# A change to a kernel

A Trainium2 kernel in raw Bass. Each change is traced through the code before it is run; then its result is given, and at the end why.

## The inputs

From the reference program:

~~~python
D_MODEL = 1024
BATCH = 1
SEQ = 1024
DEPTH = 2
GRID_W = 64
CTX_LEN = 256
ROPE_BASE = 10000.0
A_HEADS = 4
A_DQK = D_MODEL // (8 * A_HEADS)
A_DV = 2 * A_DQK
A_WIDTH = A_HEADS * A_DV
A_QK = A_HEADS * 2 * A_DQK
Q_BLOCK = 128
B_HEADS = 4
B_DK = D_MODEL // (4 * B_HEADS)
B_DV = D_MODEL // (4 * B_HEADS)
B_WIDTH = B_HEADS * B_DV
B_QK = B_HEADS * B_DK
RET_CHUNK = 128
RET_LOG_GAMMA = tuple(math.log(1.0 - 2.0 ** (-5 - h)) for h in range(B_HEADS))
C_GROUPS = 4
C_WIDTH = D_MODEL // 4
C_GW = C_WIDTH // C_GROUPS
POOL_WINDOWS = (2, 4, 8, 16)
D_WIDTH = D_MODEL // 4
CONV_K = 31
MIX_WIDTH = A_WIDTH + B_WIDTH + C_WIDTH + D_WIDTH
D_FF = ((8 * D_MODEL + 3 * 256 - 1) // (3 * 256)) * 256
COL_SIZES = (A_QK, A_WIDTH, B_QK, B_WIDTH, A_QK, B_QK, B_WIDTH, B_WIDTH, C_WIDTH, 2 * D_WIDTH)
CTX_COLS = A_QK + A_WIDTH + B_QK + B_WIDTH
IN_COLS = sum(COL_SIZES)
kernel_name = 'hybrid_diffusion_parallel_groups'
_drawn_inputs = setup_inputs
def setup_inputs(seed: int = 0) -> dict:
    key = jax.random.key(seed)
    ks = jax.random.split(key, 28)
    L, D = DEPTH, D_MODEL
    def nrm(k, shape, s):
        return jax.random.normal(k, shape, jnp.float32) * s
    def gain(k, shape):
        return 1.0 + 0.1 * jax.random.normal(k, shape, jnp.float32)
    return {
        'x': nrm(ks[0], (BATCH, SEQ, D), 1.0),
        'c': nrm(ks[1], (BATCH, D), 1.0),
        'ctx': nrm(ks[2], (BATCH, CTX_LEN, D), 1.0),
        'c_ctx': nrm(ks[3], (D,), 1.0),
        'w_ada': nrm(ks[4], (L, D, 6 * D), 0.5 * D ** -0.5),
        'b_ada': nrm(ks[5], (L, 6 * D), 0.02),
        'g_pre_mix': gain(ks[6], (L, D)),
        'g_post_mix': gain(ks[7], (L, D)),
        'g_pre_ffn': gain(ks[8], (L, D)),
        'g_post_ffn': gain(ks[9], (L, D)),
        'w_in': nrm(ks[10], (L, D, IN_COLS), D ** -0.5),
        'w_out': nrm(ks[11], (L, MIX_WIDTH, D), MIX_WIDTH ** -0.5),
        'lam_q1': nrm(ks[12], (L, A_DQK), 0.1),
        'lam_k1': nrm(ks[13], (L, A_DQK), 0.1),
        'lam_q2': nrm(ks[14], (L, A_DQK), 0.1),
        'lam_k2': nrm(ks[15], (L, A_DQK), 0.1),
        'g_subln': gain(ks[16], (L, A_DV)),
        'w_pool': nrm(ks[17], (L, C_GROUPS, C_GW, C_GW), C_GW ** -0.5),
        's_pool': 0.5 + 0.1 * jax.random.normal(ks[18], (L, C_WIDTH), jnp.float32),
        'conv_w': nrm(ks[19], (L, CONV_K, 1, D_WIDTH), CONV_K ** -0.5),
        'conv_b': nrm(ks[20], (L, D_WIDTH), 0.02),
        'conv_ln_g': gain(ks[21], (L, D_WIDTH)),
        'conv_ln_b': nrm(ks[22], (L, D_WIDTH), 0.02),
        'w_conv_out': nrm(ks[23], (L, D_WIDTH, D_WIDTH), D_WIDTH ** -0.5),
        'w_ffn_gate': nrm(ks[24], (L, D, D_FF), D ** -0.5),
        'w_ffn_up': nrm(ks[25], (L, D, D_FF), D ** -0.5),
        'w_ffn_down': nrm(ks[26], (L, D_FF, D), D_FF ** -0.5),
    }
def setup_inputs(seed=0):
    import zlib
    import numpy as np
    out = dict(_drawn_inputs(seed))
    spreads = {}
    factors = {'lam_q1': 26.857,
     'lam_k1': 5.361,
     'lam_q2': 8.0,
     'lam_k2': 200.0,
     'conv_b': 8.0,
     'conv_ln_g': 2.724,
     'conv_ln_b': 35.899,
     'g_subln': 3.816,
     's_pool': 3.522}
    for name, (base, spread) in spreads.items():
        noise = np.random.default_rng([zlib.crc32(name.encode()), seed]).standard_normal(out[name].shape)
        drawn = base * np.exp(spread * noise) if base else spread * noise
        out[name] = jnp.asarray(drawn.astype(out[name].dtype))
    for name, factor in factors.items():
        out[name] = (out[name] * factor).astype(out[name].dtype)
    return out
~~~

## The kernel

This version passes the check below. Parts that the changes do not touch are left out, as marked.

~~~python
import math
from contextlib import ExitStack
import numpy as np
import concourse.bass as bass
from concourse import mybir
ALU = mybir.AluOpType
ACT = mybir.ActivationFunctionType
AX = mybir.AxisListType
F32 = mybir.dt.float32
F16 = mybir.dt.float16
P = 128
D = 1024
# ... lines 13 to 22 left out
HA, DQ, DV = 4, 32, 64
# ... lines 24 to 27 left out
WS, XS = 64.0, 16.0
UNS = 1.0 / (WS * XS)
H, U, G, Y = 0, 8, 16, 24
# ... lines 31 to 34 left out
SCORE = DQ ** -0.5 / (XS * XS)
# ... lines 36 to 70 left out
class Chain:
    def __init__(self, eng, s):
        self.eng, self.s, self.base, self.k = eng, s, 0, 0
    def link(self, ins):
        ins.then_inc(self.s, 1)
        self.k += 1
        self.eng.wait_ge(self.s, self.base + self.k)
    def mark(self, ins):
        ins.then_inc(self.s, 1)
        self.k += 1
        return self.k
    def reach(self, k):
        self.eng.wait_ge(self.s, self.base + k)
    def enter(self, r, per):
        self.outer = self.base + self.k
        self.base, self.k = self.outer + r * per, 0
    def leave(self, n, per):
        assert self.k == per, (self.k, per)
        self.base, self.k = self.outer + n * per, 0
def build(nc, a, out):
    with ExitStack() as ctx:
        def sb(name, shape, dt=F32):
            return ctx.enter_context(nc.sbuf_tensor(name, shape, dt))
        def sem(name):
            return ctx.enter_context(nc.semaphore(name))
# ... lines 96 to 111 left out
        lamv = tiny[:, 8:24]
# ... lines 113 to 116 left out
        nbias = tiny[:, 8:12].rearrange("p (b c) -> p b c", b=2)
        den = tiny[:, 12:16].rearrange("p (b c) -> p b c", b=2)
        beta = tiny[:, 24:26]
        st8 = sb("st8", [P, 4, 8])
        rec, rinv = st8[:, 3, 0:8].rearrange("p (h c) -> p h c", c=2), st8[:, 2, 4:8]
# ... lines 122 to 165 left out
        P1 = [R[:, U + i, :] for i in range(2)]
        P2 = [R[:, U + 2 + i, :] for i in range(2)]
        Wt = [R[:, U + 4 + i, :] for i in range(2)]
        wtb = [R[:, row, c0:c0 + w] for row, c0, w in ((U + 6, 0, 512), (U + 6, 512, 512), (U + 6, 1024, 256), (U + 7, 768, 512))]
        AO = R[:, U + 7, 0:768].rearrange("p (i h e) -> p i h e", i=3, h=HA)
        halfsum = tiny[:, 44:44 + DV]
        csil = cpad[:, 0:2 * KD].rearrange("p (k s) -> p k s", s=2)
        pick = tiny[:, 44 + DV:46 + DV]
        ada_rows = SW[:, 512:640]
        pv_head, o_cols = PS[:, 7, 0:P], PS[:, 7, 256:512]
        headT = SW[:, 0:512].rearrange("p (h c) -> p h c", h=HA)
        cross = rtab[:, 0:8]
        wend = rtab[:, 8:16]
        g128 = rtab[:, 16:18]
        PAIRS = KD // 2
        PER_LAYER = dict(
            cd_tab=64, pads_zero=1, glu=2, conv=TAPS * 4, pooled=2, pool_ps=6, pool_hi=6, pool_done=6,
            mean_ps=1, centered=2, cd_sq=2, var_ps=1, ln_root=1, zed=2, zed_tanh=2, silu=2, pw_ps=6, pw_hi=6, pw_done=6,
            b_tab=32, gate_tanh=4, roped_ps=12, roped=12, d_tab=16,
            states_zero=1, tr_ps=NTILE, v_tok=NTILE, k_tok=NTILE, vw=NTILE, vw_fwd=NTILE, kv_ps=NTILE, state=NTILE - 1, kv_fwd=NTILE - 1,
            state_fwd=NTILE - 1,
            sc_ps=NTILE, masked=NTILE, y_ps=NTILE, y_mid=NTILE, y_root=NTILE, y_norm=NTILE,
            yt_ps=NTILE, yb_sum=NTILE, yb_hi=NTILE, yb_done=NTILE,
            a_tab=32, stk_tab=16, swapped=16 * 4 * (P // 16), cosed=12, rot=12, rot_hi=12, rot_lo=12, stk_ps=48, stk_act=36, stk_dve=12,
            a_ps=8, a_out=8, vt_ps=NTILE, vt_done=NTILE, g_tanh=2 * FPARTS[0], ffn_hi=2 * FPARTS[0], ffn_lo=2 * FPARTS[0],
            t_sum=4 * PAIRS, t_hi=4 * PAIRS, t_lo=4 * PAIRS,
            s_sum=4 * (NF - FPARTS[0]), s_hi=7 * (NF - FPARTS[0]), s_lo=7 * (NF - FPARTS[0]), s_done=7 * (NF - FPARTS[0]),
            s_first=NF - FPARTS[0], s_read=7 * (NF - FPARTS[0]), s_tanh=2 * (NF - FPARTS[0]),
            s_prod=3 * (NF - FPARTS[0]), s_half=2 * (NF - FPARTS[0]), s_low=2 * (NF - FPARTS[0]))
        S = {n: sem(n) for n in
             ("consts smalls b_ada csil c_tanh lam_dots lam_exp ada_used ada_rows ada_done pick vec_ready small_const w_hi w_lo units "
              "slot_free act_own dve_own pool_own h_in out_done y_sq_ready y_sq_used h_sq_ready h_sq_used sumsq mean_sq root diag spread inv u_scaled u_hi u_done h_rows h_saved h_back "
              "o_ps o_sum o_var o_pow o_norm ot_ps ot_hi ot_done").split()}
        S |= {n: sem(n) for n in PER_LAYER}
        gu_landed = [sem(f"gu_landed{j}") for j in range(2)]
        ada_landed = [sem(f"ada_landed{i}") for i in range(KD)]
# ... lines 202 to 208 stand in the diff
        def arow(i):
            return R[:, H + i, :]
        def arow16(i, c0, c1):
            return R16[:, H + i, c0:c1]
        def swap_row(i):
            return R[:, (H + 6, H + 7, U, U + 1)[i], :]
        TILE_TURNS = 3
        TAIL = 2
        def a_units(l):
            return [(v, 0 if v >= 20 else first_tok(l)) for v in (18, 19, 20, 21)]
        def a_chunks(l):
            return [(v, c0, c1, c0 == tr, c1 == TOK) for v, tr in a_units(l) for c0, c1 in spans(tr)]
        def a_turns(l):
            n = TILE_TURNS * (NTILE - first_tok(l) // P)
            steps = [(c, k, c1 - c0) for c, (_, c0, c1, _, _) in enumerate(a_chunks(l)) for k in range(KD) if c and c < len(a_chunks(l)) - TAIL]
            total, cum, turns = sum(w for _, _, w in steps), 0, [[] for _ in range(n)]
            for c, k, w in steps:
                turns[min(n - 1, cum * n // total)].append((c, k))
                cum += w
            return turns
        def a_done(l):
            return {c: x for x, turn in enumerate(a_turns(l)) for c, k in turn if k == KD - 1}
        def a_inner(l, c):
            return sum(not last for _, _, _, _, last in a_chunks(l)[:c])
        def a_out_at(l, n, turn):
            end = lambda n, turn: TILE_TURNS * n + (2 * turn - 1)
            before = end(n, 0) if turn else end(n - 1, 1)
            return [c for c, x in sorted(a_done(l).items()) if before < x <= end(n, turn)]
        def a_tile(l, v):
            c = next(c for c, (w, _, _, _, last) in enumerate(a_chunks(l)) if w == v and last)
# ... lines 239 to 307 left out
        def s_base(l, q, per):
            return per * (l * (NF - FPARTS[0]) + sum(FPARTS[1:q]))
# ... lines 310 to 316 left out
        def s_free(nf, t):
            before = [x for x in range(t) if s_slot(nf, x) == s_slot(nf, t)]
            return before[-1] if before else None
# ... lines 320 to 330 left out
        def ffn_passes(l):
            out_, done = [], 0
            for q, nf in enumerate(FPARTS):
                for h, (a0, a1) in enumerate(halves(l) if q == 0 else [(first_tok(l), TOK)]):
                    out_.append((q, nf, h, a0, a1, done))
                    done += nf
# ... lines 337 to 355 left out
        def tiles_before(l, run):
            return l * NTILE + (CT if run == "l" and not first_tok(l) else 0)
        def heads_before(l, run, name):
            total = 0
            for x in range(l + 1):
                for kind, _, nt, nk in attend_runs(x):
                    if (x, kind) == (l, run):
                        return total
                    per = {"scores": 2, "exps": 2, "wt_ps": len(key_groups(nk)), "wt": len(key_groups(nk)),
                           "pv": len(key_groups(nk))}.get(name, 1)
                    total += HA * nt * per
        def key_groups(nk):
            return [(g, min(4, nk - g)) for g in range(0, nk, 4)]
# ... lines 369 to 372 left out
        def back(r, h, n):
            return (r, h - n) if h >= n else (r - 1, HA + h - n)
# ... lines 375 to 388 left out
        def ada_step(l, run, h):
            return ADA_STEPS[l].get(h, ()) if run == "l" else ()
        ffn_ring = [T[:, :], X[:, 0:1024]]
        def pairs(eng, n, body, start=0):
            for i in range(2 * start):
                body(i, i, 0)
            if n > 2 * start + 2:
                with eng.Fori(start, n // 2 - 1) as r:
# ... lines 397 to 401 left out
        def _(sp):
# ... lines 403 to 422 left out
            def stream(u0, n, K, src, then=None):
# ... lines 424 to 430 left out
                with sp.Fori(start, n // 2) as r:
# ... lines 432 to 437 left out
            for l in range(LAYERS):
# ... lines 439 to 490 left out
                with sp.Fori(0, LAT // P) as r:
# ... lines 492 to 554 left out
        def _(pe):
            mm = nc.tensor.matmul
            def gemm_unit(u, j, K, row0, t0, rows_from=None, t1=TOK, half_of=None, ready=("u_done", 1), into=None):
                into = j if into is None else into
                pe.wait_ge(S["w_lo"], u + 1)
                if not (isinstance(u, int) and u < 2):
# ... lines 561 to 612 left out
            def gemm(u0, n, K, row0, t0, then=lambda i, j, r: None, rows_from=None, t1=TOK, half_of=None, first_unit=None):
                def body(i, j, r):
                    first = isinstance(i, int) and i == 0
# ... lines 616 to 673 left out
            def ffn_modulation(i, j, turn):
                if not (isinstance(i, int) and i == 0):
# ... lines 676 to 678 left out
            def strassen(l, q, nf):
                u = unit0(l, "down", q)
                done, read = s_base(l, q, 7), s_base(l, q, 7)
                pe.wait_ge(S["t_lo"], at("t_lo", l + 1))
                for t in range(7 * nf):
                    p, b = divmod(t, 7)
                    tokens = PRODUCTS[b]
                    pe.wait_ge(S["s_lo"], done + t + 1)
# ... lines 687 to 696 left out
                    for k in range(PAIRS):
                        for x, (w, part) in enumerate(((whi, 0), (whi, 1), (wlo, 0))):
                            for o, n, cols in pieces(l):
                                if isinstance(tokens, str):
# ... lines 701 to 711 left out
            def attend(l, run, t_first, nt, nk):
                s, before = (lambda n: S[n]), (lambda n: heads_before(l, run, n))
                groups = key_groups(nk)
                NG, keys, done = len(groups), nk * P, tiles_before(l, run)
                def scores(r, h, c, shape=None):
                    n = 4 * r + h
                    if not (isinstance(r, int) and n == 0):
                        pe.wait_ge(s("exps"), 2 * n + (c - 1) + before("exps"))
                    if shape is not None:
                        modulation_end(*shape)
                    for k0 in range(0, keys, 512):
                        k1 = min(k0 + 512, keys)
                        if c and k0 == 1024 and not (isinstance(r, int) and n < 2):
                            pe.wait_ge(s("wt"), NG * n - NG + before("wt"))
                        last = mm(slot(c)[:, k0:k1], Qst[:, 2 * h + c, bass.ds((t_first + r) * P, P)],
                                  Kst[:, 2 * h + c, k0:k1], start=True, stop=True)
                    last.then_inc(s("scores"), 1)
                def turn(r, h, p):
                    n = 4 * r + h
                    k0, m = groups[p]
                    if p == 0:
                        pe.wait_ge(s("w"), n + 1 + before("w"))
                    if p == 2:
                        pe.wait_ge(s("exps"), (2 * n + 4 if not (isinstance(r, int) and n == 4 * nt - 1) else 2 * n + 2) + before("exps"))
                    elif not (isinstance(r, int) and n == 0 and p == 0):
                        pe.wait_ge(s("wt"), NG * n + p + before("wt"))
                    o = turned(p, m * P)
                    for i in range(m):
                        last = nc.tensor.transpose(o[:, i * P:(i + 1) * P],
                                                   Wt[h % 2][:, (k0 + i) * P:(k0 + i + 1) * P], ident[:, :])
                    last.then_inc(s("wt_ps"), 1)
                def values(r, h, p):
                    n = 4 * r + h
                    k0, m = groups[p]
                    pe.wait_ge(s("wt"), NG * n + (p + 1) + before("wt"))
                    for i in range(m):
                        k, b = k0 + i, DV * ((k0 + i) % 2)
                        last = mm(pv_head[b:b + DV, :], vtok[:, k, h * DV:(h + 1) * DV],
                                  WTb(h, p)[:, i * P:(i + 1) * P], start=(k < 2), stop=(k >= nk - 2))
                    last.then_inc(s("pv"), 1)
                def token_major(r):
                    pe.wait_ge(s("pv_out"), 4 * r + HA + before("pv_out"))
                    for h in range(HA):
                        last = mm(o_cols[:, h * DV:(h + 1) * DV], headT[:, h, :], halfsum, start=True, stop=True)
                    last.then_inc(S["o_ps"], 1)
                def modulation(r, h):
                    for i in ada_step(l, run, h):
# ... lines 759 to 761 left out
                def modulation_end(r, h):
                    for i in ada_step(l, run, h):
                        ada_final(ADA_PER[l] * r + (ada0(l) + i), PSF[:, bass.ds(2 * ADA_PER[l] * r + (ADA_COL + 2 * i), 2)])
                def turn_out(r):
                    pe.wait_ge(S["o_norm"], r + (done + 1))
# ... lines 767 to 771 left out
                def tile(r, first=False, last=False):
                    for h in range(HA):
                        two = h >= 2 or not first
                        if two:
                            for p in range(1, NG):
                                turn(*back(r, h, 2), p)
                        scores(r, h, 1)
                        early = h < 2 and not first
                        if early:
                            pe.wait_ge(s("pv_out"), 4 * r + (h - 2) + before("pv_out"))
# ... lines 782 to 784 left out
                        if h == 3 and not first:
                            pe.wait_ge(s("pv_out"), 4 * r + 1 + before("pv_out"))
# ... lines 787 to 789 left out
                        if h < HA - 1 or not last:
                            scores(*((r, h + 1) if h < HA - 1 else (r + 1, 0)), 0, back(r, h, 1) if h or not first else None)
                        else:
                            pe.wait_ge(s("exps"), 8 * nt - 1 + before("exps"))
                            modulation_end(r, h - 1)
                        if h > 2 or not first:
                            pe.wait_ge(s("pv_out"), 4 * r + (h - 2) + before("pv_out"))
                        if h == 2 and not first:
                            pe.wait_ge(S["o_sum"], r + done)
                        if h == 3 and not first:
                            pe.wait_ge(S["ot_done"], r + done)
                        if not early:
                            modulation(r, h)
                        if two:
                            for p in range(NG):
                                values(*back(r, h, 2), p)
                scores(0, 0, 0)
                tile(0, first=True)
                if nt > 2:
                    with pe.Fori(1, nt - 1) as r:
                        tile(r)
                tile(nt - 1, last=True)
                modulation_end(nt - 1, HA - 1)
                for h in (HA - 2, HA - 1):
                    if h == HA - 1:
                        turn(nt - 1, h, 0)
                    for p in range(1, NG):
                        turn(nt - 1, h, p)
                    pe.wait_ge(s("pv_out"), 4 * nt - HA + h + before("pv_out"))
                    for p in range(NG):
# ... lines 820 to 840 left out
            for l in range(LAYERS):
# ... lines 842 to 1030 left out
                for run, t_first, nt, nk in attend_runs(l):
                    attend(l, run, t_first, nt, nk)
                    pe.wait_ge(S["ot_done"], tiles_before(l, run) + nt)
# ... lines 1034 to 1040 left out
                for q, nf, h, a0, a1, done in ffn_passes(l):
# ... lines 1042 to 1079 left out
        def _(act):
            A = nc.scalar.activation
            own = Chain(act, S["act_own"])
            def hi_part(v, j, K):
                act.wait_ge(w_landed[j], 8 * v + (16 - 8 * j))
                if not (isinstance(v, int) and v < 2):
# ... lines 1086 to 1103 left out
            def strassen(l, q, nf):
                done, read, prod, low = s_base(l, q, 7), s_base(l, q, 7), s_base(l, q, 3), s_base(l, q, 2)
# ... lines 1106 to 1115 left out
                for t in range(7 * nf):
# ... lines 1117 to 1120 left out
                    if t == 7 * nf - 1:
                        act.wait_ge(S["s_done"], done + 7 * nf - 2)
                        u = unit0(l, "down", q)
                        hi_part(u, 0, UK[u])
                    if b == 0:
# ... lines 1126 to 1128 left out
                        act.wait_ge(S["s_done"], done + t + 1)
# ... lines 1130 to 1141 left out
            def units(u0, n, evac, after=None, ahead=None):
                def body(i, j, r):
                    nxt = u0 + i + 1
                    if isinstance(i, int) and i == n - 1 and after is not None:
                        after()
                    elif isinstance(i, int):
# ... lines 1148 to 1151 left out
                    if ahead and not (isinstance(i, int) and i == 0):
# ... lines 1153 to 1195 left out
            def attend(l, run, t_first, nt, nk):
                s, before = (lambda n: S[n]), (lambda n: heads_before(l, run, n))
                groups = key_groups(nk)
                NG, keys, done = len(groups), nk * P, tiles_before(l, run)
                def exps(r, h, c):
                    n = 4 * r + h
                    if c:
                        act.wait_ge(s("maxed"), n + 1 + before("maxed"))
                        own.link(A(nbias[:, h % 2, c:c + 1], smax[:, h % 2, c:c + 1], ACT.Copy, scale=-SCORE))
                    else:
                        act.wait_ge(s("nbias"), n + 1 + before("nbias"))
                    if not (isinstance(r, int) and n < 2):
                        act.wait_ge(s("w"), n - 1 + before("w"))
                    A((P1, P2)[c][h % 2][:, 0:keys], slot(c)[:, 0:keys], ACT.Exp, scale=SCORE,
                      bias=nbias[:, h % 2, c:c + 1], accum_out=den[:, h % 2, c:c + 1]).then_inc(s("exps"), 1)
                def wt_copy(r, h, p):
                    n = 4 * r + h
                    w = groups[p][1] * P
                    act.wait_ge(s("wt_ps"), NG * n + (p + 1) + before("wt_ps"))
                    if p or not (isinstance(r, int) and n < 2):
                        if not (isinstance(r, int) and n == 0):
                            act.wait_ge(s("pv"), (NG * n + (p + 1 - (NG if p else 2 * NG))) + before("pv"))
                    A(WTb(h, p)[:, 0:w], turned(p, w), ACT.Copy).then_inc(s("wt"), 1)
                def pv_copy(r, h):
                    headed(r, h)
                    if not (isinstance(r, int) and r == 0):
                        act.wait_ge(S["o_ps"], r + done)
                    A(headT[:, h, :], pv_head, ACT.Copy).then_inc(s("pv_out"), 1)
                def out_hi(r):
                    act.wait_ge(S["ot_ps"], r + (done + 1))
                    A(hlr(Y, 2, 0, (t_first + r) * P, P), o_cols.rearrange("p (j t) -> p j t", j=2),
                      ACT.Copy, scale=sm(l, "g_sub")).then_inc(S["ot_hi"], 1)
                def headed(r, h):
                    act.wait_ge(s("pv"), NG * (4 * r + h + 1) + before("pv"))
                def modulation_rows(r, h):
                    for i in ada_step(l, run, h):
                        ada_out(ADA_PER[l] * r + (ada0(l) + i), PS[:, 7, P:2 * P])
                def tile(r, first=False):
                    for h in range(HA):
# ... lines 1235 to 1240 left out
                        if h >= 2 or not first:
                            for p in range(1, NG):
                                wt_copy(*back(r, h, 2), p)
                        exps(r, h, 0)
# ... lines 1245 to 1248 left out
                        exps(r, h, 1)
                per = HA
                tile(0, first=True)
                with act.Fori(1, nt) as r:
                    own.enter(r - 1, per)
                    tile(r)
                own.leave(nt - 1, per)
                headed(nt - 1, 1)
                modulation_rows(nt - 1, HA - 1)
                pv_copy(nt - 1, 1)
                for p in range(1, NG):
                    wt_copy(nt - 1, HA - 2, p)
                pv_copy(nt - 1, 2)
                for p in range(NG):
                    wt_copy(nt - 1, HA - 1, p)
# ... lines 1264 to 1270 left out
            A(lamv[:, 4:8], lamv[:, 0:4], ACT.Exp).then_inc(S["lam_exp"], 1)
# ... lines 1272 to 1287 left out
            for l in range(LAYERS):
# ... lines 1289 to 1319 left out
                def a_chunk_out(c):
# ... lines 1321 to 1325 left out
                    A(arow(v - 16)[:, c0:c1], PS[:, a_bank(c), 0:c1 - c0], ACT.Copy, scale=UNS * XS
# ... lines 1327 to 1329 left out
                def a_row(v, into):
                    act.wait_ge(S["units"], u0 + v + 1)
                    tr = 0 if v < 18 else t0
                    A(arow(v - 16)[:, tr:TOK], slot(into, tr), ACT.Copy, scale=UNS * XS).then_inc(S["slot_free"], 1)
# ... lines 1334 to 1350 left out
                for e in range(2):
                    for c, (c0, c1) in enumerate(sp0):
                        n = e * len(sp0) + c
                        act.wait_ge(S["pw_ps"], at("pw_ps", l) + n + 1)
                        A(hl(Y + 6 + e, 0, c0, c1), PS[:, n, 0:c1 - c0], ACT.Copy,
                          scale=XS * 0.5).then_inc(S["pw_hi"], 1)
# ... lines 1357 to 1377 left out
                def gated_hi(n):
                    t = n + tq
                    act.wait_ge(S["yb_sum"], at("yb_sum", l) + n + 1)
                    A(hlr(Y + 2, 2, 0, t * P, P), R[:, G + 6:G + 8, t * P:(t + 1) * P], ACT.Copy,
                      scale=XS * 0.5 * UNS).then_inc(S["yb_hi"], 1)
                for n in range(NTILE - tq):
# ... lines 1384 to 1391 left out
                    own.link(last)
# ... lines 1393 to 1415 left out
                for run, t_first, nt, nk in attend_runs(l):
                    attend(l, run, t_first, nt, nk)
# ... lines 1418 to 1439 left out
                for q, nf, h, a0, a1, done in ffn_passes(l):
                    def ffn_evac(i, j, r):
# ... lines 1442 to 1444 left out
                        else:
                            act.wait_ge(S["slot_free"], i + (unit0(l, "gu", q, h) + 1))
                            A(hlr(G + r, 1, 0, a0, a1 - a0) if isinstance(r, int) else
# ... lines 1448 to 1506 left out
        def _(dve):
            TS, TT, STT = nc.vector.tensor_scalar, nc.vector.tensor_tensor, nc.vector.scalar_tensor_tensor
            RED = nc.vector.tensor_reduce
            own = Chain(dve, S["dve_own"])
            def lo_part(v, j, K):
                dve.wait_ge(S["w_hi"], v + 1)
                STT(wlo[:, j, 0:K, :], stage[:, j, 0:K, :], WS, whi[:, j, 0:K, :],
                    ALU.mult, ALU.subtract).then_inc(S["w_lo"], 1)
            def block_lo(l, q, nf, t):
# ... lines 1516 to 1523 left out
                STT(wlo[:, j, k0:k0 + PAIRS, :], w, -WS if b == 4 else WS, whi[:, j, k0:k0 + PAIRS, :],
                    ALU.mult, ALU.subtract).then_inc(S["s_lo"], 1)
            def strassen(l, q, nf):
                done, read, prod, low = s_base(l, q, 7), s_base(l, q, 7), s_base(l, q, 3), s_base(l, q, 2)
                def gather(t, dst, src, after):
                    p, b = divmod(t, 7)
                    dve.wait_ge(S["s_done"], done + t + 1)
# ... lines 1531 to 1537 left out
                def gated(p, n):
                    dve.wait_ge(S["s_tanh"], low + 2 * p + 1 + n)
                    last = STT(s_temp(l, 4 + n), s_temp(l, 4 + n), 1.0, s_temp(l, n), ALU.add, ALU.mult)
# ... lines 1541 to 1543 left out
                    else:
                        own.link(last)
                    dve.wait_ge(S["s_read"], read + 7 * p + (4, 5)[n == 0])
                    STT(s_temp(l, 4 + n), s_temp(l, 4 + n), 2.0 ** -17, s_temp(l, (2, 3)[n]), ALU.mult, ALU.mult
# ... lines 1548 to 1585 left out
            def units(u0, n, evac, after=None, ahead=None):
                def body(i, j, r):
                    nxt = u0 + i + 1
                    if isinstance(i, int) and i == n - 1 and after is not None:
                        after()
                    elif isinstance(i, int):
# ... lines 1592 to 1595 left out
                    if ahead and not (isinstance(i, int) and i == 0):
# ... lines 1597 to 1599 left out
            def mean_square(k):
# ... lines 1601 to 1608 left out
                TS(per_tok[:, 0, 0:n], PS[:, 7, 0:n], 1.0 / D, 1e-6, ALU.mult, ALU.add).then_inc(S["mean_sq"], 1)
# ... lines 1610 to 1645 left out
            def add_rows(k, row0, rows):
# ... lines 1647 to 1656 left out
                for x, d in enumerate(rows):
                    mark = own.base + own.k
                    if x + 1 < len(rows):
                        scale(rows[x + 1])
                    dve.wait_ge(S["dve_own"], mark)
                    for st, c0, c1 in streams(a0, a1):
                        last = STT(R[:, H + d, c0:c1], R[:, row0 + d, c0:c1], vv(l, 2, norm, st, d),
# ... lines 1664 to 1669 left out
                if i == slots["root2"]:
                    inverse_root(k + 1)
                rows = slots["u"][i]
                if amid:
                    scale_rows(k + 1, rows[:2], False)
                    amid()
                    rows = rows[2:]
                scale_rows(k + 1, rows, KD - 1 in rows)
            def attend(l, run, t_first, nt, nk):
                s, before = (lambda n: S[n]), (lambda n: heads_before(l, run, n))
                groups = key_groups(nk)
                NG, keys, done = len(groups), nk * P, tiles_before(l, run)
                def maxima(r, h, c):
                    n = 4 * r + h
                    dve.wait_ge(s("scores"), 2 * n + (c + 1) + before("scores"))
                    red = RED(smax[:, h % 2, c:c + 1], slot(c)[:, 0:keys], AX.X, ALU.max)
                    if c:
                        red.then_inc(s("maxed"), 1)
                        return
                    return own.mark(red)
                def bias(r, h, maximum):
                    n = 4 * r + h
                    own.reach(maximum)
                    if not (isinstance(r, int) and n < 2):
                        dve.wait_ge(s("exps"), 2 * n - 3 + before("exps"))
                    TS(nbias[:, h % 2, 0:1], smax[:, h % 2, 0:1], -SCORE, lamv[:, 12 + l:13 + l],
                       ALU.mult, ALU.add).then_inc(s("nbias"), 1)
                def inverse(r, h):
                    dve.wait_ge(s("exps"), 2 * (4 * r + h) + 2 + before("exps"))
                    return own.mark(nc.vector.reciprocal(rec[:, h, :], den[:, h % 2, :]))
# ... lines 1700 to 1715 stand in the diff
                       rinv[:, :].rearrange("p (h e) -> p h e", e=1).to_broadcast([P, HA, DV]), ALU.mult).then_inc(S["o_sum"], 1)
                    dve.wait_ge(S["o_sum"], r + (done + 1))
                    own.link(TT(AO[:, 1, :, :], AO[:, 0, :, :], AO[:, 0, :, :], ALU.mult))
                    own.link(RED(st8[:, 0, 0:4], AO[:, 1, :, :], AX.X, ALU.add))
                    TS(st8[:, 1, 0:4], st8[:, 0, 0:4], 1.0 / DV, 1e-5, ALU.mult, ALU.add).then_inc(S["o_var"], 1)
                def out_norm(r):
                    dve.wait_ge(S["o_pow"], r + (done + 1))
                    if not (isinstance(r, int) and r == 0):
                        dve.wait_ge(S["ot_ps"], r + done)
                    TT(AO[:, 2, :, :], AO[:, 0, :, :], st8[:, 2, 0:4].rearrange("p (h e) -> p h e", e=1).to_broadcast([P, HA, DV]),
                       ALU.mult).then_inc(S["o_norm"], 1)
                def out_lo(r):
                    dve.wait_ge(S["ot_hi"], r + (done + 1))
                    STT(hlr(Y, 2, 1, (t_first + r) * P, P), o_cols.rearrange("p (j t) -> p j t", j=2),
                        sm(l, "g_sub"), hlr(Y, 2, 0, (t_first + r) * P, P), ALU.mult, ALU.subtract).then_inc(S["ot_done"], 1)
                def tile(r, first=False):
                    for h in range(HA):
                        maximum = maxima(r, h, 0)
                        if h or not first:
                            inverted = inverse(*back(r, h, 1))
                        bias(r, h, maximum)
                        if h or not first:
                            combine(*back(r, h, 1), inverted, r - 1 if h == 3 and not first else None)
                        maxima(r, h, 1)
                        if h == 2 and not first:
# ... lines 1741 to 1747 stand in the diff
                    tile(r)
                own.leave(nt - 1, per)
                combine(nt - 1, HA - 1, inverse(nt - 1, HA - 1))
                out_sum(nt - 1)
                out_norm(nt - 1)
                out_lo(nt - 1)
            def modulation(group, first, n, col):
                dve.wait_ge(S["ada_done"], first + n)
                dve.wait_ge(S["b_ada"], 16 * group + 16)
                mod = T[:, 384:384 + 2 * n]
                own.link(TT(mod.rearrange("p (m s) -> p m s", s=2), PSF[:, col:col + 2 * n].rearrange("p (m s) -> p m s", s=2),
                            bada[:, 0:n].rearrange("p (m s) -> p m s", s=1).to_broadcast([P, n, 2]), ALU.add))
                for b in range(n // KD):
                    l, m = divmod(first // KD + b, 6)
                    norm, kind = divmod(m, 3)
                    src = mod[:, 2 * KD * b:2 * KD * (b + 1)].rearrange("p (d s) -> p s d", s=2)
                    gain = sm(l, "g_post" if kind == 2 else "g_pre", KD * norm, KD).rearrange(
                        "p (s d) -> p s d", s=1).to_broadcast([P, 2, KD])
                    if kind == 0:
                        last = TS(vec[:, l, 1, norm], src, XS, None, ALU.mult)
                    elif kind == 1:
                        own.link(STT(vec[:, l, 0, norm], src, 1.0, gain, ALU.add, ALU.mult))
                        last = TS(vec[:, l, 0, norm], vec[:, l, 0, norm], XS, None, ALU.mult)
                    else:
                        last = TT(vec[:, l, 2, norm], src, gain, ALU.mult)
                last.then_inc(S["vec_ready"], 1)
            dve.wait_ge(S["smalls"], 64)
            lamq = T[:, 0:256].rearrange("p (m x e) -> p m x e", m=4, x=2)
            own.link(TT(T[:, 256:384].rearrange("p (m e) -> p m e", m=4), lamq[:, :, 0, :], lamq[:, :, 1, :], ALU.mult))
            RED(lamv[:, 0:4], T[:, 256:384].rearrange("p (m e) -> p m e", m=4), AX.X, ALU.add).then_inc(S["lam_dots"], 1)
            dve.wait_ge(S["c_tanh"], 1)
            cs = csil[:, :, :].rearrange("p k s -> p (k s)")
            own.link(STT(cs, T[:, 768:784], 1.0, cs, ALU.add, ALU.mult))
            TS(cs, cs, 0.5, None, ALU.mult).then_inc(S["csil"], 1)
            dve.wait_ge(S["lam_exp"], 1)
            dve.wait_ge(S["lam_dots"], 1)
            e2 = lamv[:, 4:8].rearrange("p (l x) -> p l x", x=2)
            s2 = lamv[:, 0:4].rearrange("p (l x) -> p l x", x=2)
            own.link(TT(lamv[:, 8:10], e2[:, :, 0], e2[:, :, 1], ALU.subtract))
            own.link(TT(lamv[:, 14:16], s2[:, :, 0], s2[:, :, 1], ALU.max))
            for l in range(LAYERS):
                own.link(TS(lamv[:, 10 + l:11 + l], lamv[:, 8 + l:9 + l], -1.0, -LAM_INIT[l], ALU.mult, ALU.add))
                own.link(TS(sm(l, "g_sub"), sm(l, "g_sub"), XS * (1.0 - LAM_INIT[l]), None, ALU.mult))
                own.link(TS(sm(l, "s_pool", 0, 2), sm(l, "s_pool", 0, 2), XS, None, ALU.mult))
            own.link(TS(lamv[:, 12:14], lamv[:, 14:16], 0.0, -1.0, ALU.max, ALU.mult))
# ... lines 1793 to 1805 left out
            for l in range(LAYERS):
# ... lines 1807 to 1810 left out
                def gated_input(j):
                    dve.wait_ge(S["slot_free"], u0 + (2, 6)[j])
                    for p0, c0, n in segs(l):
                        last = STT(Xpad[:, j, p0:p0 + n], Gpad[:, j, p0:p0 + n], 1.0, Xpad[:, j, p0:p0 + n],
# ... lines 1815 to 1818 left out
                def tap(j, n):
                    for x, (p0, c0, w) in enumerate(segs(l)):
# ... lines 1821 to 1823 left out
                        if isinstance(n, int) and n == 0:
                            TS(acc, src, wv, sm(l, "conv_b", j), ALU.mult, ALU.add).then_inc(S["conv"], 1)
                        else:
                            dve.wait_ge(S["conv"], at("conv", l) + j * TAPS * NS + NS * n + (x + 1 - NS))
                            STT(acc, src, wv, acc, ALU.mult, ALU.add).then_inc(S["conv"], 1)
# ... lines 1829 to 1846 left out
                for i in range(6):
# ... lines 1848 to 1851 left out
                    else:
                        dve.wait_ge(S["gate_tanh"], at("gate_tanh", l) + i - 1)
                        STT(R[:, G + 4 + i, t0:], R[:, G + 4 + i, t0:], 1.0, slot(i % 2, t0),
                            ALU.add, ALU.mult).then_inc(S["slot_free"], 1)
                    for m, (row, c0, c1) in rope_turn(l, i):
                        dve.wait_ge(S["roped_ps"], at("roped_ps", l) + m + 1)
                        TT(T[:, 0:c1 - c0], PS[:, 6 + m % 2, 0:c1 - c0], xrow(3)[:, c0:c1], ALU.mult)
                        own.link(TT(R[:, row, c0:c1], R[:, row, c0:c1], xrow(2)[:, c0:c1], ALU.mult))
                        TT(R[:, row, c0:c1], R[:, row, c0:c1], T[:, 0:c1 - c0], ALU.add).then_inc(S["roped"], 1)
                        dve.wait_ge(S["roped"], at("roped", l) + m + 1)
                def pool_out(n0, n1):
                    for n in range(n0, n1):
                        j, (c0, c1) = n // len(sp0), sp0[n % len(sp0)]
                        dve.wait_ge(S["pool_hi"], at("pool_hi", l) + n + 1)
                        STT(hl(Y + 4 + j, 1, c0, c1), PS[:, 6 + n % 2, 0:c1 - c0], sm(l, "s_pool", j),
                            hl(Y + 4 + j, 0, c0, c1), ALU.mult, ALU.subtract).then_inc(S["pool_done"], 1)
                dve.wait_ge(S["mean_ps"], at("mean_ps", l) + 1)
                for j in range(2):
                    acc = R[:, Y + 6 + j, t0:]
                    STT(acc, slot(0, t0), -1.0 / 256, acc, ALU.mult, ALU.add).then_inc(S["centered"], 1)
# ... lines 1872 to 1874 left out
                own.link(nc.vector.reciprocal(xrow(2)[:, t0:], xrow(2)[:, t0:]))
                for j in range(2):
                    acc = R[:, Y + 6 + j, t0:]
                    own.link(TT(acc, acc, xrow(2)[:, t0:], ALU.mult))
                    TS(acc, acc, sm(l, "ln_g", j), sm(l, "ln_b", j), ALU.mult, ALU.add).then_inc(S["zed"], 1)
                pool_out(0, 2)
                lo_part(u0 + 18, 0, KD)
                for j in range(2):
                    dve.wait_ge(S["zed_tanh"], at("zed_tanh", l) + j + 1)
                    STT(xrow(j)[:, t0:], xrow(j)[:, t0:], 1.0, R[:, Y + 6 + j, t0:],
                        ALU.add, ALU.mult).then_inc(S["silu"], 1)
                pool_out(2, 4)
                for e in range(2):
                    for c, (c0, c1) in enumerate(sp0):
                        n = e * len(sp0) + c
                        dve.wait_ge(S["pw_hi"], at("pw_hi", l) + n + 1)
                        STT(hl(Y + 6 + e, 1, c0, c1), PS[:, n, 0:c1 - c0], XS * 0.5,
# ... lines 1892 to 1902 left out
                for i in range(NTILE - 1):
# ... lines 1904 to 1910 left out
                    for q in range(2):
                        for b in (0, 64):
                            last = STT(Sb[b:b + 64, nx, q * 64:(q + 1) * 64], Sb[b:b + 64, t, q * 64:(q + 1) * 64],
# ... lines 1914 to 1921 left out
                def forward_state(t):
                    if t > 1:
                        dve.wait_ge(S["state_fwd"], at("state_fwd", l) + t - 1)
                    for q in range(2):
                        last = STT(Sf[:, t, q * 64:(q + 1) * 64], Sf[:, t - 1, q * 64:(q + 1) * 64], g128[:, q:q + 1],
# ... lines 1927 to 1937 left out
                def centre(n):
# ... lines 1939 to 1942 left out
                    own.link(last)
                    if n >= 2:
                        dve.wait_ge(S["yt_ps"], at("yt_ps", l) + n - 1)
                    own.link(TT(ysum[n % 2], PS[:, 1, :], ycross, ALU.add))
                    own.link(RED(st8[:, 0, :], y8(n), AX.X, ALU.add))
                    own.link(TS(st8[:, 1, :], st8[:, 0, :], 1.0 / 64, None, ALU.mult))
                    TT(y8(n), y8(n), b8(st8[:, 1, :]), ALU.subtract).then_inc(S["y_mid"], 1)
                def normalise(n):
                    dve.wait_ge(S["y_root"], at("y_root", l) + n + 1)
                    own.link(nc.vector.reciprocal(st8[:, 1, :], st8[:, 3, :]))
                    TT(y8(n), y8(n), b8(st8[:, 1, :]), ALU.mult).then_inc(S["y_norm"], 1)
                def gated(n):
# ... lines 1955 to 1957 left out
                    own.link(TT(gates, PS[:, 3, :].rearrange("p (j t) -> p j t", j=4), gates, ALU.mult))
                    TT(gates[:, 0:2, :], gates[:, 0:2, :], gates[:, 2:4, :], ALU.add).then_inc(S["yb_sum"], 1)
                def gated_lo(n):
                    t = n + tq
                    dve.wait_ge(S["yb_hi"], at("yb_hi", l) + n + 1)
                    STT(hlr(Y + 2, 2, 1, t * P, P), R[:, G + 6:G + 8, t * P:(t + 1) * P], XS * 0.5 * UNS,
# ... lines 1964 to 1989 left out
                for m in range(len(rotary(l)) + 2):
                    if m < len(rotary(l)):
# ... lines 1992 to 1994 left out
                        own.link(TT(swapped[:, c0:c1], swapped[:, c0:c1], rope_sin[:, c0:c1], ALU.mult))
# ... lines 1996 to 2010 left out
                for run, t_first, nt, nk in attend_runs(l):
                    attend(l, run, t_first, nt, nk)
# ... lines 2013 to 2025 left out
                for q, nf, h, a0, a1, done in ffn_passes(l):
                    def ffn_evac(i, j, r):
                        if j == 0:
                            dve.wait_ge(S["g_tanh"], at("g_tanh", l) + r + (done + 1))
                            STT(xrow(2)[:, a0:a1], xrow(1)[:, a0:a1], 1.0, slot(0, a0, a1), ALU.add, ALU.mult).then_inc(S["slot_free"], 1)
                        else:
                            dve.wait_ge(S["units"], i + (unit0(l, "gu", q, h) + 1))
                            dve.wait_ge(S["slot_free"], i + unit0(l, "gu", q, h))
                            STT(xrow(3)[:, a0:a1], xrow(2)[:, a0:a1], 2.0 ** -17, slot(1, a0, a1), ALU.mult, ALU.mult).then_inc(S["slot_free"], 1)
                            dve.wait_ge(S["ffn_hi"], at("ffn_hi", l) + r + (done + 1))
# ... lines 2036 to 2047 left out
                    def down_evac(i, j, r):
                        if q:
                            dve.wait_ge(S["units"], i + (unit0(l, "down", q) + 1))
                            row = R[:, bass.ds(Y + i, 1), t0:]
                            STT(row, slot(j, t0).rearrange("p (a t) -> p a t", a=1), UNS, row,
# ... lines 2053 to 2071 left out
                    for half, (b0, b1) in enumerate(halves(l)):
                        for i in range(KD):
# ... lines 2074 to 2082 left out
                            STT(row, slot(i % 2, b0, b1), UNS, row, ALU.mult, ALU.add).then_inc(S["slot_free"], 1)
# ... lines 2084 to 2102 left out
        def _(pool):
            TT = nc.gpsimd.tensor_tensor
# ... lines 2105 to 2131 left out
            pool.memset(beta[:, :], 0.0)
# ... lines 2133 to 2135 left out
            for l in range(LAYERS):
# ... lines 2137 to 2151 left out
                for j in range(2):
                    pool.wait_ge(S["slot_free"], u0 + 3 + j)
                    src = Hpad[:, j, :]
                    a_, b_ = Hpad[:, 2, :], Hpad[:, 3, :]
                    own.link(TT(a_[:, 1:PADW], src[:, 0:PADW - 1], src[:, 1:PADW], ALU.add))
                    own.link(TT(b_[:, 2:PADW - 1], a_[:, 1:PADW - 2], a_[:, 3:PADW], ALU.add))
                    if j:
                        own.link(TT(a_[:, 4:PADW - 3], b_[:, 2:PADW - 5], b_[:, 6:PADW - 1], ALU.add))
                        own.link(TT(b_[:, 8:PADW - 7], a_[:, 4:PADW - 11], a_[:, 12:PADW - 3], ALU.add))
                    for half, w in ((0, a_), (64, b_)):
                        for p0, c0, n in segs(l):
                            last = TT(R[half:half + 64, Y + 2 + j, c0:c0 + n], w[half:half + 64, p0:p0 + n],
                                      R[half:half + 64, H + 5 + j, c0:c0 + n], ALU.mult)
                    own.link(last)
                    for p0, c0, n in segs(l):
                        last = TT(R[:, Y + 2 + j, c0:c0 + n], R[:, Y + 2 + j, c0:c0 + n], src[:, p0:p0 + n], ALU.subtract)
                    last.then_inc(S["pooled"], 1)
                    pool.wait_ge(S["pooled"], at("pooled", l) + j + 1)
                pool.wait_ge(S["silu"], at("silu", l) + 2)
                pool.memset(Sf[:, 0, :], 0.0)
                pool.memset(Sb[:, B_ORDER[0], :], 0.0).then_inc(S["states_zero"], 1)
                pool.wait_ge(S["pw_ps"], at("pw_ps", l) + 2 * len(spans(t0)))
                for i in range(NTILE):
                    pool.wait_ge(S["v_tok"], at("v_tok", l) + i + 1)
                    if i >= 2:
                        pool.wait_ge(S["kv_ps"], at("kv_ps", l) + i - 1)
                    TT(heads(vw_fwd[:, (i % 2) * 256:(i % 2) * 256 + 256]), heads(vtok[:, B_ORDER[i], :]), by_head(8, 0),
                       ALU.mult).then_inc(S["vw_fwd"], 1)
                pool.wait_ge(S["a_tab"], at("a_tab", l) + 32)
                for i, c0, c1 in rotary(l):
# ... lines 2182 to 2192 stand in the diff
                for i in range(KD):
                    norm_slot(i, OUT_SLOTS[l], k1)
                    add_square(step_of(4 * l + 1, 1), i)
                for i in range(2 * FPARTS[0]):
                    norm_slot(i, GATE_SLOTS, step_of(4 * l + 1, 1))
                pool.wait_ge(S["u_done"], rows_before(4 * l + 2, 1) + KD)
                for k in range(PAIRS):
                    for m in range(4):
                        dst = t_row(l, 4 * k + m)
                        for o, w, (c1, c2) in pieces(l):
                            row = lambda r, part, c: half_row(U + k + (PAIRS if r else 0), part, c, c + w, l)
                            d = dst[:, o:o + w]
                            if m == 0:
                                own.link(TT(d, row(0, 0, c2), row(0, 0, c1), ALU.subtract))
                                own.link(TT(d, d, row(0, 1, c2), ALU.add))
                                last = TT(d, d, row(0, 1, c1), ALU.subtract)
                            elif m == 1:
                                own.link(TT(d, row(1, 0, c2), t_row(l, 4 * k)[:, o:o + w], ALU.subtract))
                                last = TT(d, d, row(1, 1, c2), ALU.add)
                            elif m == 2:
                                own.link(TT(d, row(1, 0, c2), row(0, 0, c2), ALU.subtract))
                                own.link(TT(d, d, row(1, 1, c2), ALU.add))
                                last = TT(d, d, row(0, 1, c2), ALU.subtract)
                            else:
                                own.link(TT(d, t_row(l, 4 * k + 1)[:, o:o + w], row(1, 0, c1), ALU.subtract))
                                last = TT(d, d, row(1, 1, c1), ALU.subtract)
                        last.then_inc(S["t_sum"], 1)
                        if m < 2:
                            pool.wait_ge(S["t_sum"], at("t_sum", l) + 4 * k + m + 1)
                for q in range(1, len(FPARTS)):
# ... lines 2223 to 2340 left out
~~~

## The check

Each version is built for the chip and then run in the instruction-level simulator with its race detector on. The run must end, and the outputs must be finite and agree with the reference within bounds. A version can fail by a data race, a semaphore race, a deadlock, NaN or inf, wrong values, a read of memory that it has not written, or a refusal by the build. The simulator fills memory that was never written with NaN and refuses most reads of bytes that still belong to an earlier tile.

## Change 1, to the kernel above

~~~diff
--- before.py
+++ after.py
@@ -202,7 +202,7 @@
         w_landed = [sem(f"w_landed{j}") for j in range(2)]
         ffn_ring_landed = [sem(f"ffn_ring_landed{j}") for j in range(2)]
         ring_landed = [sem(f"ring_landed{j}") for j in range(3)]
-        S |= {n: sem(n) for n in "scores nbias maxed exps w wt_ps wt pv pv_out".split()}
+        S |= {n: sem(n) for n in "scores nbias maxed exps ratio w wt_ps wt pv pv_out".split()}
         X16 = X[:, :].bitcast(F16)
         STACK_BANKS = (6, 7, 0, 3)
         VALUE_BANKS = (1, 4, 2, 5)
@@ -1700,16 +1700,12 @@
                 def combine(r, h, inverted, norm=None):
                     n = 4 * r + h
                     own.reach(inverted)
-                    ratio = own.mark(STT(beta[:, 0:1], den[:, h % 2, 0:1], lamv[:, 10 + l:11 + l], rec[:, h, 1:2], ALU.mult, ALU.mult))
+                    STT(beta[:, h % 2:h % 2 + 1], den[:, h % 2, 0:1], lamv[:, 10 + l:11 + l], rec[:, h, 1:2],
+                        ALU.mult, ALU.mult).then_inc(s("ratio"), 1)
                     if h == HA - 1:
                         own.mark(TS(rinv, rec[:, :, 0], 1.0 / XS, None, ALU.mult))
                     if norm is not None:
                         out_norm(norm)
-                    own.reach(ratio)
-                    if not (isinstance(r, int) and n < 2):
-                        dve.wait_ge(s("wt_ps"), NG * n - NG + before("wt_ps"))
-                    STT(Wt[h % 2][:, 0:keys], P2[h % 2][:, 0:keys], beta[:, 0:1], P1[h % 2][:, 0:keys],
-                        ALU.mult, ALU.add).then_inc(s("w"), 1)
                 def out_sum(r):
                     dve.wait_ge(S["o_ps"], r + (done + 1))
                     TT(AO[:, 0, :, :], o_cols.rearrange("p (h e) -> p h e", h=HA),
@@ -1741,7 +1737,7 @@
                             out_sum(r - 1)
                         if h == 3 and not first:
                             out_lo(r - 1)
-                per = 4 + 8 + 1 + 2
+                per = 4 + 4 + 1 + 2
                 tile(0, first=True)
                 with dve.Fori(1, nt) as r:
                     own.enter(r - 1, per)
@@ -2182,11 +2178,24 @@
                     pool.wait_ge(S["swapped"], at("swapped", l) + 16 * (i + 1) * (P // 16))
                     TT(arow(i)[:, c0:c1], arow(i)[:, c0:c1], rope_cos[:, c0:c1], ALU.mult).then_inc(S["cosed"], 1)
                 for run, t_first, nt, nk in attend_runs(l):
-                    done = tiles_before(l, run)
-                    with pool.Fori(0, nt) as r:
-                        pool.wait_ge(S["o_var"], r + (done + 1))
+                    done, NG, keys = tiles_before(l, run), len(key_groups(nk)), nk * P
+                    before = lambda name: heads_before(l, run, name)
+                    def combine(n):
+                        pool.wait_ge(S["ratio"], n + 1 + before("ratio"))
+                        if n >= 2:
+                            pool.wait_ge(S["wt_ps"], NG * n - NG + before("wt_ps"))
+                        nc.gpsimd.scalar_tensor_tensor(
+                            Wt[n % 2][:, 0:keys], P2[n % 2][:, 0:keys], beta[:, n % 2:n % 2 + 1], P1[n % 2][:, 0:keys],
+                            ALU.mult, ALU.add).then_inc(S["w"], 1)
+                    def out_root(r):
+                        pool.wait_ge(S["o_var"], r + done + 1)
                         TT(st8[:, 2, 0:4], st8[:, 1, 0:4], nhalf[:, 0:1].to_broadcast([P, 4]),
                            ALU.pow).then_inc(S["o_pow"], 1)
+                    for n in range(HA * nt):
+                        if n % HA == 2 and n > HA:
+                            out_root(n // HA - 1)
+                        combine(n)
+                    out_root(nt - 1)
                 k1, k3 = step_of(4 * l + 1, 0), step_of(4 * l + 3, 0)
                 for d in range(KD):
                     add_square(k1, d)
~~~

### Trace

1. Hunks in order.
- Line 205: adds semaphore `ratio`.
- DVE `combine`: the ratio STT writes `beta[:, h % 2]` and increments `ratio` instead of an own mark. `own.reach(ratio)`, the `wt_ps` wait and the `Wt` STT with its `w` increment leave DVE.
- DVE `per`: 15 becomes 11.
- Pool: its `Fori` over `o_var` becomes an unrolled list of `combine(n)` (writes `Wt`, increments `w`) and `out_root(r)` (writes `st8[:, 2, 0:4]`, increments `o_pow`).

2. Semaphore `ratio`. `heads_before` falls to its default of 1 per head, so Pool waits for n + 1 + before. DVE increments once per `combine`, 4·nt per run. For n=0 in the first run the target is 1; for the last head it is 4·nt. The increments come from one engine in head order, and `w` now comes only from Pool in head order, so the existing waits on `w` keep their meaning. The printed names and lists add up to roughly 150 semaphores, against the 256 on the core, of which some are reserved.

3. The `per` constant. One tile(r) marks: `maxima` with c=0, 4; `inverse`, 4; `rinv`, 1 (the head with `h == HA - 1`); `out_sum`'s two links, 2. That is 11 = 4+4+1+2, and `assert self.k == per` holds.

4. Does DVE overwrite `beta` while Pool still reads it? Head n+2 reuses the column. DVE reaches that STT only after `inverse`, which waits `exps` ≥ 2(n+2)+2. ACT's exps for head n+2 waits `w` ≥ (n+2)−1 = n+1, so Pool's combine(n) has finished. For n=0: `w` ≥ 1, then `exps` ≥ 6, then the write for head 2. Closed by `act.wait_ge(s("w"), n - 1 + before("w"))`.

5. Are Pool's inputs complete, and safe from the next writer? `P1` and `P2` come from the two exps of head n; DVE waits 2n+2 before the reciprocal and the ratio, so Pool inherits that through `ratio`. The next exps on the same rows waits `w` as in step 4. `den[:, h % 2]` is rewritten by that same exps, after `w`, which follows `ratio`, which follows DVE's read. All ordered.

6. `Wt[n % 2]` against PE's transposes. Pool waits `wt_ps` ≥ NG·n − NG, which covers heads 0..n−2; n=2 needs NG, head 0's transposes. For n<2 of a later run there is no direct wait, but `ratio` comes from DVE after the previous run's `out_lo`. That waits `ot_hi`, behind `o_norm` and hence `o_sum`, whose `o_ps` wait follows every PV product of the run and so every transpose. The order carries over.

7. Can Pool's new order lock up? For n=6 Pool runs out_root(0) first, waiting `o_var` 1. DVE makes that in `out_sum(0)` at h==2 of tile 1, after ratio(5). `out_sum(0)` needs `o_ps` 1, hence head 3's `w`; Pool did combine(3) and combine(5) before out_root(0). `out_norm(0)` runs in DVE's combine of head 6, after ratio(6), and Pool's out_root(0) does not wait for ratio(6). A middle trip, n=4r+2, has the same shape. After the last combine, out_root(nt−1) waits `o_var` nt, made in `out_sum(nt-1)`. The roots are 0..nt−2 at n=6,10,… and then nt−1: nt in all. No cycle appears in the printed waits.

8. Operand legality. Pool's STT has SBUF operands only: rows of `R`, plus `beta`, a [P,1] column. The Trainium skill's page on GPSIMD forbids PSUM, which is not touched here. It does not say whether `scalar_tensor_tensor` is offered on that engine; this stays a small risk. `beta` has two columns, `tiny[:, 24:26]`, both set by Pool's memset and each written by DVE before its `ratio` increment.

9. What did the removed `Wt` STT guard besides `Wt`? Its `w` increment was a DVE signal issued after the `rinv` TS. The `rinv` line is `own.mark(TS(rinv, rec[:, :, 0], ...))`, and its mark is never passed to `own.reach`. Its reader is `out_sum`, the multiply of `o_cols` by the broadcast `rinv`, after only `dve.wait_ge(S["o_ps"], r + (done + 1))`. Does something still order that write before that read?

10. Inside the tiles: for head 4r−1, `rinv` is written in tile r at h=0. At h=1, `maxima` makes a later mark and `bias` does `own.reach(maximum)`, a count that includes the `rinv` mark. `out_sum(r-1)` comes at h=2. So tiles 0..nt−2 are covered.

11. At the tail the code is `combine(nt - 1, HA - 1, inverse(nt - 1, HA - 1))`, then `out_sum(nt - 1)`. After `own.leave`, k=0. The inverse mark makes k=1 and `own.reach(inverted)` waits 1. The ratio STT increments `ratio` and makes no mark. `rinv` makes k=2. `norm` is None. Next comes the `o_ps` wait, then the read of `rinv`. No wait on `dve_own` at 2 stands between.

12. Does `o_ps` imply it indirectly? Backwards: `o_ps` follows `pv_out`, then `pv`, `wt`, `wt_ps`, then PE's wait on `w` for the last head. Before the change, that `w` came from a DVE STT placed after `rinv` on the same queue, so its completion covered `rinv`. Now `w` comes from Pool, whose wait is `ratio`, and that increment belongs to the STT placed before `rinv`. The other DVE signals into the chain, such as `nbias`, `maxed` and `o_sum` of earlier tiles, are older still. No DVE instruction after `rinv` signals anyone before `out_sum`.

13. So the tail has a same-engine write of `st8[:, 2, 4:8]` followed by a read with no semaphore covering the write. The Trainium skill's VectorE page says the DRAIN does not make a same-engine read-after-write safe, and that a semaphore is needed. The kernel's own habit of `own.link` before each dependent read agrees. In time `rinv` is probably long finished, so the values would likely be right; the missing edge is what the race detector looks for.

14. Remaining places. The other `st8[:, 2]` columns keep their order through `o_var` and `o_pow`. `rec` is rewritten by the next tile's inverse, which waits `exps` ≥ 2n+2, behind a `maxed` that DVE signals after the readers of `rec`. Neither adds a fault.

15. Weighing. Counts, deadlock, `beta`, `P1`/`P2` and `Wt` close. The unordered `rinv` pair occurs at the end of every attention run, first in layer 0's first run, and does not depend on the schedule. Pool's support for the STT is the lesser doubt, as a build refusal. The forecast is a data race reported on `rinv` between the TS in DVE's last `combine` and the multiply in `out_sum(nt - 1)`.

Verdict before the run: it fails with a data race (chance of passing: 10 in 100).

### Result

The version was refused by the build.

~~~text
ValueError: I-25519: Engine Pool is invalid for TensorScalarPtr instruction. Must be DVE. A scalar_tensor_tensor runs only on the Vector engine (DVE), and the compiler refuses the program. Use nc.vector.scalar_tensor_tensor
  line 2346, in kernel: build(nc, aps, out)
  line 2098, in build: @block.gpsimd
  line 2197, in _: combine(n)
  line 2187, in combine: nc.gpsimd.scalar_tensor_tensor(
~~~

## Trying a fix

The message refuses `nc.gpsimd.scalar_tensor_tensor(` at line 2187, reached from `combine(n)` at line 2197: that instruction runs only on the Vector engine. Step 8 left this as a small risk. Change 1 set it off by moving the `Wt` formula, `P2` times `beta` plus `P1`, to Pool in one instruction. A repair that keeps the product and sum on Pool must use forms that Pool takes. The kernel's Pool code already uses `TT` with a broadcast column, `nhalf[:, 0:1].to_broadcast([P, 4])`, and in-place `TT` behind `own.link`. Two such instructions serve, with `w` only on the second. The build stopped before the fault of steps 9 to 13 could show, so the `rinv` write also has to be waited for; `own.link` does that without changing `per`.

~~~diff
--- before.py
+++ after.py
@@ -1704,5 +1704,5 @@
                         ALU.mult, ALU.mult).then_inc(s("ratio"), 1)
                     if h == HA - 1:
-                        own.mark(TS(rinv, rec[:, :, 0], 1.0 / XS, None, ALU.mult))
+                        own.link(TS(rinv, rec[:, :, 0], 1.0 / XS, None, ALU.mult))
                     if norm is not None:
                         out_norm(norm)
@@ -2185,7 +2185,7 @@
                         if n >= 2:
                             pool.wait_ge(S["wt_ps"], NG * n - NG + before("wt_ps"))
-                        nc.gpsimd.scalar_tensor_tensor(
-                            Wt[n % 2][:, 0:keys], P2[n % 2][:, 0:keys], beta[:, n % 2:n % 2 + 1], P1[n % 2][:, 0:keys],
-                            ALU.mult, ALU.add).then_inc(S["w"], 1)
+                        own.link(TT(Wt[n % 2][:, 0:keys], P2[n % 2][:, 0:keys],
+                                    beta[:, n % 2:n % 2 + 1].to_broadcast([P, keys]), ALU.mult))
+                        TT(Wt[n % 2][:, 0:keys], Wt[n % 2][:, 0:keys], P1[n % 2][:, 0:keys], ALU.add).then_inc(S["w"], 1)
                     def out_root(r):
                         pool.wait_ge(S["o_var"], r + done + 1)
~~~

Both new Pool instructions are plain `tensor_tensor` on SBUF operands, so the refusal should go. `own.link` orders the product before the sum, and `w` on the sum covers both. The `rinv` link closes the tail pair and still counts one, leaving `per` at 11. The main risk is a left-out access to the `Wt` rows or to the second `beta` column that DVE's queue used to order and Pool does not inherit. A pass is likelier than not. Chance of passing: 73 in 100.

The patched version passed the check.

The run confirms that the refusal is gone and that the kernel passes the check; the patched version was not run on a chip. The patch cures the fault and keeps the product and sum on Pool. Neither hunk was tested alone, so the need for the `rinv` wait is not proven by a run. Its `own.link` also waits in every tile, though step 10 shows only the tail lacked an order; waiting there alone would serve.

## Why change 1 failed

The deciding rule comes from the refusal itself: the three-operand form belongs to the Vector engine, whatever its operands' shapes or memories. No semaphore value or memory access enters into it, because the build stops first. Before the change the same product and sum stood in DVE's own `combine` as `STT`, so the rule was met.

On a chip. The build refuses this version, so no program exists and nothing reaches a chip.

The trace in hindsight. Step 8 went wrong. It left the instruction's support on Pool as "a small risk". Legal memories and shapes were checked; the opcode's legality on Pool was not settled. The printed code gave a hint: every such call before the change is DVE's `STT`, while Pool's printed work is `TT` and `memset`.

Step 15 also ranked badly: a refusal comes before any simulated race, so even a certain race could not be met first.

Steps 9 to 13 named a second fault, the unreached `rinv` mark at the tail. Their argument holds on the printed lines, but no run showed that race: the failing version was not simulated, and the patched version already has the wait. The count 4+4+1+2 in step 3 stands.

To carry over. When a change moves an instruction to another engine, settle first whether that engine accepts that instruction form, since the build refuses before any race can show. Also check, as with `rinv` here, which older writes the moved instruction's increment used to cover.
